# A change to a kernel

A Trainium2 kernel in raw Bass. Each change is traced through the code before it is run; then its result is given, and at the end why.

## The inputs

From the reference program:

~~~python
D_MODEL = 1024
BATCH = 1
SEQ = 512
DEPTH = 1
HEAD_DIM = 64
ROPE_THETA = 10000.0
RMS_EPS = 1e-6
NEG_INF = -1e30
Q_BLOCK = 64
A_HEADS = 8
IDX_HEADS = 8
IDX_DIM = 32
DSA_TOPK_MAX = 256
B_HEADS = 8
B_KV_HEADS = 2
B_GROUP = B_HEADS // B_KV_HEADS
CMP_LEN = 32
CMP_STRIDE = 16
CMP_HIDDEN = 128
SLC_LEN = 64
SLC_TOPN = 16
WINDOW = 512
N_GROUPS = 4
EXPERTS_PER_GROUP = 8
N_EXPERTS = N_GROUPS * EXPERTS_PER_GROUP
TOP_K_INNER = 2
D_EXPERT = 256
MOE_BLOCK = 256
IN_SPLITS = (A_HEADS * HEAD_DIM, HEAD_DIM, HEAD_DIM, IDX_HEADS * IDX_DIM, IDX_DIM, IDX_HEADS,
             B_HEADS * HEAD_DIM, 6 * B_KV_HEADS * HEAD_DIM, 3 * B_HEADS, D_MODEL, D_MODEL)
IN_WIDTH = sum(IN_SPLITS)
SPLIT_POINTS = tuple(int(v) for v in np.cumsum(IN_SPLITS)[:-1])
DEPTH_2 = 2
MIX_WIDTH = D_MODEL
ATT_WIDTH = MIX_WIDTH // 2
FOURIER_WIDTH = MIX_WIDTH - ATT_WIDTH
N_HEADS = 8
HEAD_DIM_2 = ATT_WIDTH // (2 * N_HEADS)
V_HEAD_DIM = 2 * HEAD_DIM_2
N_FGROUPS = 4
Q_BLOCK_2 = 128
def setup_inputs(seed=0):
    out = dict(first_inputs(seed))
    for name, value in second_inputs(seed + 1).items():
        if name != "x":
            out[name + "_2"] = value
    return out
def setup_inputs(seed=0):
    import zlib
    import numpy as np
    out = dict(_drawn_inputs(seed))
    spreads = {}
    factors = {'pe_k': 8.0,
     'b_group': 8.0,
     'b_expert': 8.0,
     'norm_final': 2.699,
     'ln_in_g_2': 5.126,
     'ln_in_b_2': 3.022,
     'subln_g_2': 38.45,
     'b_f_2': 34.529,
     'ln1_g_2': 3.953,
     'ln1_b_2': 3.587,
     'ln2_g_2': 3.871,
     'ln2_b_2': 10.131}
    for name, (base, spread) in spreads.items():
        noise = np.random.default_rng([zlib.crc32(name.encode()), seed]).standard_normal(out[name].shape)
        drawn = base * np.exp(spread * noise) if base else spread * noise
        out[name] = jnp.asarray(drawn.astype(out[name].dtype))
    for name, factor in factors.items():
        out[name] = (out[name] * factor).astype(out[name].dtype)
    return out
~~~

## The kernel

This version passes the check below. Parts that the changes do not touch are left out, as marked.

~~~python
from contextlib import ExitStack
import math
import numpy as np
import concourse.bass as bass
from concourse import mybir
F32 = mybir.dt.float32
F32R = mybir.dt.float32r
I32 = mybir.dt.int32
U32 = mybir.dt.uint32
ALU = mybir.AluOpType
ACT = mybir.ActivationFunctionType
AX = mybir.AxisListType.X
P = 128
S = 512
D = 1024
NT = S // P
TOPK = 128
NEXP = 32
CAP = 64
NOVER = 15
TCOLS = 48
BIG = 1e30
NOROW = 2048
ALPHA = (2.0 * 2) ** 0.25
SC32 = 32.0 ** -0.5
LAM = [0.8 - 0.6 * math.exp(-0.3 * l) for l in range(2)]
RAW = 4
HL = 3
QA, KA, VA, QI, KI, WI, QB, KVB, GB = 0, 512, 576, 640, 896, 928, 936, 1448, 2216
LINE, LINE_AT = 512, 64
class Memory:
    def __init__(self, nc):
        self.nc, self.n = nc, 0
        self.base = (nc.sbuf_base + 63) // 64 * 64
        self.size = (nc.sbuf_usable_end - self.base) // 32 * 8
        self.pos = 0
    def place(self, dt, *dims):
        n = int(np.prod(dims))
        if dt == F32R and n >= 128:
            self.line()
        t = self.nc.alloc_sbuf_tensor_at(f"m{self.n}", [P, n], dt, offset=self.base + 4 * self.pos)
        self.n += 1
        self.pos += (n + 7) // 8 * 8
        assert self.pos <= self.size, (self.pos, self.size)
        ap = t[:, :]
        if len(dims) == 2:
            ap = ap.rearrange("p (a b) -> p a b", a=dims[0])
        elif len(dims) == 3:
            ap = ap.rearrange("p (a b c) -> p a b c", a=dims[0], b=dims[1])
        return ap
    def line(self):
        while (self.base + 4 * self.pos - LINE_AT) % LINE:
            self.pos += 8
    def f(self, *dims):
        return self.place(F32, *dims)
    def r(self, *dims):
        return self.place(F32R, *dims)
class Chain:
    def __init__(self, e, sem, n=0):
        self.e, self.sem, self.n = e, sem, n
    def wait(self, back=0):
        if self.n > back:
            self.e.wait_ge(self.sem, self.n - back)
    def inc(self, inst):
        inst.then_inc(self.sem, 1)
# ... lines 66 to 76 stand in the diff
        for c in cols:
            for k in range(0, kt, ks):
                chunks.append((v[:, k:k + ks, c:c + cw], ks, cw))
                if k + 2 * ks <= kt:
                    twins[len(chunks) - 1] = v[:, k:k + 2 * ks, c:c + cw]
    add("proj", io["w_in"], 8, 2, range(0, 2240, 448), 448)
    add("gates", io["w_in"], 8, 4, range(2240, 4288, 256), 256)
    for c in range(0, 1024, 256):
        add("branch", io["w_br_a"], 4, 4, [c], 256)
        add("branch", io["w_br_b"], 4, 4, [c], 256)
    add("wout", io["w_out"], 8, 2, (0, 512), 512)
    for x in range(NEXP + 1):
        if x < NEXP:
            add(f"up{x}", io["w_gate_up"][x], 8, 2, [0], 512, "(p k) n -> p k n")
        if x > 0:
            add(f"down{x - 1}", io["w_down"][x - 1], 2, 1, [0], 1024, "(p k) n -> p k n")
    for l in range(2):
        for n, c in enumerate((0, 512, 1024, 256, 768, 1280, 1536, 1792)):
            add(f"mix{l}", io["w_in_2"][l], 8, 4, [c], 256)
        add(f"dft{l}", io["c_dft"], 4, 2, [0], 512)
        wo = io["w_o_2"][l].rearrange("(k p) n -> p k n", p=P)
        at[f"wo{l}"] = len(chunks)
        for c in (0, 512):
            for k in (4, 6, 0, 2):
                chunks.append((wo[:, k:k + 2, c:c + 512], 2, 512))
        at[f"gu{l}"] = len(chunks)
        for f in range(0, 2816, 256):
            add("_", io["w_gu_2"][l], 8, 4, [f], 256)
            add("_", io["w_gu_2"][l], 8, 4, [2816 + f], 256)
        wd = io["w_down_2"][l].rearrange("(k p) n -> p k n", p=P)
        at[f"dn{l}"] = len(chunks)
        for q, (kq, fq) in enumerate(DN_FIRST):
# ... lines 109 to 119 stand in the diff
def raw_places(n, first, end, kinds):
    loads, place, held, landed = [], [], {}, {}
# ... lines 122 to 130 stand in the diff
            continue
        cells = PAIRS[(i - first) // 2 % len(PAIRS)] if first <= i < end else SINGLES[(i - passed) % RAW]
        loads.append((i, cells, max((held[c] for c in cells if c in held), default=None)))
        landed[cells[0]] = landed.get(cells[0], 0) + 1
        for c in cells:
            held[c] = i
            place.append((c, cells[0], 16 * landed[cells[0]]))
            i += 1
    return loads, place, landed
def halves_places(n, apart, whole):
    place, before, last, r = [], [], {}, 0
    for i in range(n):
        if i in whole:
            place.append(None)
            before.append(None)
            continue
        s = HL if i in apart else r % HL
        r += i not in apart
        place.append(s)
        before.append(last.get(s))
        last[s] = i
    return place, before
def build_program(nc, io):
    with ExitStack() as ctx:
        sems = {}
        goes_on = {
            "ya0": ("x0", 16), "ya1": ("x1", 16), "ya2": ("x2", 16), "ya3": ("x3", 16),
            "ya4": ("gs0", 80), "ya5": ("gs1", 80), "h22": ("gs0", 64), "h23": ("gs1", 64), "ya6": ("gs2", 64), "ya7": ("gs3", 64), "h20": ("gl0", 64), "h21": ("gl1", 64),
            "g2": ("g1", 16), "wf": ("g1", 32), "gF": ("pos", 16), "bf": ("pos", 32), "gL": ("pe", 32), "gO": ("pe", 64),
            "wr": ("w1k", 16), "sg": ("w1k", 48), "br": ("w1v", 16), "c1": ("w1v", 48), "x": ("invf", 16), "gD": ("invf", 32), "tr_hp": ("const", 8),
            "lp": ("w2", 48), "out": ("x0", 32),
            "m_s": ("at_s", 96), "m_m": ("at_m", 96), "m_x": ("at_x", 96), "m_r": ("at_r", 48), "m_t": ("at_t", 96), "m_h": ("at_h", 48),
            "m_l": ("at_l", 48), "m_pv": ("at_pv", 48), "tr_v": ("at_p", 96), "tr_h1": ("aq_dup", 5), "jb_mm": ("aq_tr", 13),
            "jb_hi": ("aq_hi", 0), "jb_lo": ("aq_lo", 13), "m_o": ("at_oh", 8), "qk0_h": ("at_ol", 8), "qk0_l": ("cq_tr", 4),
            "n_y": ("cq_n", 4), "m_f": ("ix_rope", 50),
            "mo_ac": ("ix_acc", 27), "mo_ah": ("ix_hi", 9), "mo_al": ("ix_lo", 9), "mo_at": ("ix_dup", 9), "mo_dn": ("ix_s", 24),
            "mo_si": ("ix_relu", 24), "mo_th": ("ix_rope", 18), "mo_tl": ("ix_tr", 9), "mo_tt": ("cp_tr", 4), "mo_y": ("cp_hid", 2),
            "n_s": ("cp_dup", 4), "n_h": ("cp_w2", 4), "n_l": ("cp_w1", 2), "spl_h": ("gns", 1), "spl": ("rt_sin", 2), "w_mm": ("pj_a", 10),
            "w_h": ("pj_v", 10), "w_l": ("gt_sig", 16), "uc_h": ("mc", 2), "uc_l": ("n1_xn", 4), "uf_h": ("cp2", 2), "uf_l": ("ptc", 2),
            "fold": ("cm", 4),
            "lam": ("cp_k", 12), "lam_v": ("cp_x", 8), "lam_x": ("c_exp", 1), "subg": ("cg", 1), "toe": ("cq_s", 4), "f_pair": ("cp_v", 8),
            "f_sum": ("sc0", 4), "f_xn": ("lg", 1),
            "da_s": ("mg_v", 40), "da_hi": ("mg_x1", 8), "da_lo": ("n2_x", 8),
            "ff_s": ("tk", 99), "ff_u": ("rq_v", 0), "ff_h": ("cv", 10), "ff_l": ("ve0", 0),
        }
        products = [("pj", 15), ("gt", 8), ("mg", 8), ("wout", 6)]
        for l in range(2):
            products += [(f"fh{l}", 1), (f"k{l}", 1), (f"wo{l}", 6), (f"fg{l}", 1), (f"dn{l}", 1)]
        for i, (name, _) in enumerate(products):
            goes_on["mm_" + name] = ("mm", sum(n for _, n in products[:i]))
        goes_on.update({"mm_gate1": ("mm_gate0", 10), "mm_up1": ("mm_up0", 11), "res_dn0": ("res_wo0", 8), "res_wo1": ("res_wo0", 26),
                        "res_dn1": ("res_wo0", 34)})
        met = {}
        def sem(name):
            name = goes_on.get(name, (name,))[0]
            if name not in sems:
                sems[name] = ctx.enter_context(nc.semaphore("s_" + name))
            return sems[name]
        def at(name, n=0):
            return sem(name), goes_on.get(name, (name, 0))[1] + n
        M = Memory(nc)
        ti = M.place(I32, 96)
        bank = [ctx.enter_context(nc.psum_tensor(f"b{i}", [P, 512], F32)) for i in range(8)]
# ... lines 194 to 200 stand in the diff
        ATT = {"at_s": 96, "at_m": 96, "at_x": 96, "at_r": 48, "at_t": 96, "at_h": 48, "at_l": 48, "at_p": 96}
        for cell, a, m in ((20, "at_s", "m_s"), (22, "at_m", "m_m"), (24, "at_x", "m_x"), (26, "at_r", "m_r"), (18, "at_t", "m_t"), (16, "at_h", "m_h"), (28, "at_l", "m_l"), (30, "at_p", "tr_v")):
            goes_on[f"w_raw{cell}"] = (a, ATT[a])
            goes_on[m] = (a, ATT[a] + 16 * landed[cell])
        for c, cell in enumerate((4, 6, 8, 10, 12, 14)):
            goes_on[f"w_held{c}"] = (f"w_raw{cell}", 16 * landed[cell])
        def halved_by(i):
            assert i not in WHOLE
            return i + 1 if i < CH["up0"] else i + 1 - len(WHOLE)
        ident = M.f(P)
        zeros = M.f(256)
        mneg = M.f(4)
        eps = M.f(4)
        raw2 = [M.f(2, 1024) for _ in range(2)]
        raw = [x[:, i, :] for x in raw2 for i in range(2)]
        DUP = [M.f(512) for _ in range(2)]
        ring0 = M.pos
        whi = [M.r(1024) for _ in range(HL)]
        wlo = [M.r(1024) for _ in range(HL)]
        FX = M.pos
        PJ = M.f(4, 2240)
        RT = M.f(12, 128)
        RTr = [RT[:, i, :].rearrange("p (t d) -> p t d", t=4) for i in range(12)]
        SN, CS, NSN, NCS = RTr[4], RTr[5], RTr[6], RTr[7]
        Mc = M.f(512)
        DM = M.f(3, 512)
        PTC = [M.f(512) for _ in range(2)]
        BD = M.f(2, 2, 128)
        invf = M.f(32)
        posf = M.f(4)
        M8 = M.f(3, 8)
        GNS = M.f(4, 24)
        M.line()
        AT0 = M.pos
        TM = M.f(4, 1024)
        TM1 = M.pos
        HThi, HTlo = M.r(8, 512), M.r(8, 512)
        HT1 = M.pos
        X = M.f(4, 1024)
        XN1 = [PJ[:, t, 0:1024] for t in range(4)]
        g1, scr1 = PJ[:, 0, 1024:2048], PJ[:, 1, 1024:2048]
        st1 = M.f(16)
        M.pos = HT1
        AC = M.f(3, 512)
        KQ = M.pos
        kI = M.r(512)
        qI = [M.r(512) for _ in range(2)]
        hI = [M.r(512) for _ in range(2)]
        RL = [TM[:, 2, 0:512], TM[:, 3, 0:512], TM[:, 2, 512:1024], TM[:, 3, 512:1024]]
        GS = [M.f(512) for _ in range(4)]
        W1 = [M.f(16, 128) for _ in range(2)]
        TG = M.f(4, 512)
        KV2 = [M.f(512), M.f(512)]
        Zt = M.f(16, 64)
        hid = M.f(2, 64)
        kcT = M.f(2, 64)
        w2 = M.f(3, 64)
        peT = M.f(2, 16)
        CM = TM[:, 0, 512:640]
        CMv = CM.rearrange("p (t n) -> p t n", t=4)
# ... lines 261 to 269 left out
        QS.append(M.f(512))
# ... lines 271 to 342 left out
        raw += [x[:, i, :] for x in raw2[2:] for i in range(2)]
# ... lines 344 to 366 left out
        QT, KT = (CThi[:, 0:4, :], CTlo[:, 0:4, :]), (CThi[:, 4:8, :], CTlo[:, 4:8, :])
        VV = M.f(4, 8, 64)
        UF = (M.r(4, 512), M.r(4, 512))
        PT0 = M.pos
        PT2 = [M.f(4, 256) for _ in range(4)]
        EE0 = M.pos
        EE = [[M.f(512) for _ in range(4)] for _ in range(2)]
        WC = (M.r(2, 512), M.r(2, 512))
        UC = (M.r(4, 2), M.r(4, 2))
        sm2 = M.f(4, 64)
        e8 = M.f(3, 8)
        M.line()
        UU0 = M.pos
        UU = M.f(4, 512)
        SQ = M.f(512)
        OO = DUP
        AB = (NHlo[:, 0:4, :], NHlo[:, 4:8, :])
        M.pos = PT0
        c1, wf = M.f(256), M.f(512)
        M.pos = EE0 + 2048
        C1s, wfR = (M.r(256), M.r(256)), (M.r(512), M.r(512))
        M.pos = EE0
        gO, bO = M.f(1024), M.f(1024)
        M.pos = LAY
        FR = M.f(22, 512)
        DA = [None, (M.r(11, 256), M.r(11, 256))]
        DA[0] = (M.r(11, 256), M.r(11, 256))
        XS = M.pos
        SL = [M.f(512) for _ in range(2)]
        M.pos = XS
        WT = M.f(6, 256)
        M.pos = UU0
        gD, bD = M.f(1024), M.f(1024)
        M.pos = UU0
        SA = M.f(11, 256)
        assert M.pos <= M.size
        M.pos = XS
        whi.append(M.r(1024))
        wlo.append(M.r(1024))
        EV = DUP
        Hs = X1
        def meet(e):
            met[e] = met.get(e, 0) + 4
            e.drain().then_inc(sem("meet"), 1)
            e.wait_ge(sem("meet"), met[e])
        def view(x, i):
            _, a, b = chunks[i]
            return x[:, 0:a * b].rearrange("p (a b) -> p a b", a=a)
        def flat(x, i):
            return x[:, 0:chunks[i][1] * chunks[i][2]]
        def load_chunks(e, first, end):
            for i, cells, before in LOADS:
                if not first <= i < end:
                    continue
                if cells is None:
                    l, c = (0 if i < CH["dn1"] else 1), down_at(i)[1]
                    e.wait_ge(*at("w_used", CH[f"dn{l}"]))
                    if c >= 4:
                        e.wait_ge(*at("ff_u", 22 * l + 22))
                    for kk in range(chunks[i][1]):
                        e.dma_start(held_rows(c, kk), halves_of(chunks[i][0], kk)).then_inc(sem(f"w_held{c}"), 16)
# ... lines 428 to 433 stand in the diff
                    e.wait_ge(*at("w_used", CH["up0"]))
                elif GATED <= cells[0] < RING:
                    e.wait_ge(*at("mg_v", 40))
                elif cells[0] >= TAIL:
                    e.wait_ge(*at("w_used", CH["wout"]))
                if len(cells) == 1:
                    e.dma_start(view(raw[cells[0]], i), chunks[i][0]).then_inc(sem(f"w_raw{cells[0]}"), 16)
                else:
                    _, a, b = chunks[i]
                    d = raw2[cells[0] // 2].rearrange("p a b -> p (a b)").rearrange("p (a b) -> p a b", a=2 * a)
                    e.dma_start(d, twins[i]).then_inc(sem(f"w_raw{cells[0]}"), 16)
        def down_at(i):
            return divmod(i - CH["dn0"] if i < CH["mix1"] else i - CH["dn1"], 6)
        def held_chunk(c):
            if c < 4:
                return WH[c // 2][:, 4 * (c % 2):4 * (c % 2) + 4, 256:512]
            return WT[:, 4 * (c - 4):min(4 * (c - 4) + 4, 6), :]
        def held_rows(c, kk):
            return held_chunk(c)[:, 2 * kk:2 * kk + 2, :]
        def halves_of(w, kk):
# ... lines 454 to 473 stand in the diff
        halved = {"hi": 0, "lo": 0}
        def hi_to(e, n):
            while halved["hi"] < n:
                i = halved["hi"]
                halved["hi"] += 1
                if i in WHOLE:
                    continue
                source_in(e, i)
                if HB[i] is not None:
                    e.wait_ge(*at("w_used", HB[i] + 1))
                if i == CH["mix1"]:
                    e.wait_ge(*at("w_lo", halved_by(i - 1)))
                e.activation(split(whi[HX[i]], i), source(i), ACT.Copy).then_inc(sem("w_hi"), 1)
        def lo_to(e, n):
            while halved["lo"] < n:
                i = halved["lo"]
                halved["lo"] += 1
                if i in WHOLE:
                    continue
                e.wait_ge(*at("w_hi", halved_by(i)))
                e.tensor_tensor(split(wlo[HX[i]], i), source(i), fr(split(whi[HX[i]], i)), ALU.subtract).then_inc(sem("w_lo"), 1)
        def chunk(e, i):
            e.wait_ge(*at("w_lo", halved_by(i)))
            return view(whi[HX[i]], i), view(wlo[HX[i]], i)
        def landed_chunk(e, i):
            cell, of, n_landed = RX[i]
            e.wait_ge(*at(f"w_raw{of}", n_landed))
            return view(raw[cell], i)
        def mm3(e, out, xh, xl, yh, yl, start, stop):
            e.matmul(out, xh, yh, start=start, stop=False, skip_group_check=True)
            e.matmul(out, xh, yl, start=False, stop=False, skip_group_check=True)
            return e.matmul(out, xl, yh, start=False, stop=stop, skip_group_check=True)
        def gemm_tail(e, name, units, xhi, xlo, banks, behind):
            w = []
            for t in range(NT):
                sl = slice(t * P, t * P + P)
                for n, (i, ks) in enumerate(units):
                    if t == 0:
                        w.append(chunk(e, i))
                    hi, lo = w[n]
                    for kk, k in enumerate(ks):
                        end = n == len(units) - 1 and kk == len(ks) - 1
                        m = mm3(e, bank[banks[t]][:, :], xhi[:, k, sl], xlo[:, k, sl], hi[:, kk, :], lo[:, kk, :], False, end)
                    if t == 3:
                        m.then_inc(sem("w_used"), 1)
                if t < 3:
                    m.then_inc(sem("mm_" + name), 1)
                behind(t)
        def gemm_tok(e, name, c0, xhi, xlo, kt, width, banks, free, after=None, tail=0, behind=None, head=0):
            for j in range(len(banks)):
                last = tail if j == len(banks) - 1 else 0
                for s in range(0 if j else head, kt // 2 - last):
                    i = c0 + j * (kt // 2) + s
                    hi, lo = chunk(e, i)
                    for kk in range(2):
                        k = 2 * s + kk
                        for t in range(NT):
                            if k == 0:
                                free(e, j, t)
                            sl = slice(t * P, t * P + P)
# ... lines 534 to 547 left out
        def gemm_feat(e, name, c0, xhi, xlo, kt, bs, free, after=None):
# ... lines 549 to 562 left out
        def feat_halves(e, name, c0, xhi, xlo, bs, u, amid):
            w = []
            for half in range(2):
                c = slice(256 * half, 256 * half + 256)
                e.wait_ge(*at("tr_lo", 8 * u + 4 * half + 4))
                for f, k in [(f, k) for q in range(2) for f in range(2) for k in range(4 * q, 4 * q + 4)] if half == 0 else [(f, k) for k in range(8) for f in range(2)]:
                    if half == 0 and f == 0 and k % 4 == 0:
                        w.append(chunk(e, c0 + k // 4))
# ... lines 571 to 593 left out
        def turn_dve(e, u, t, hi, lo, banks):
            for g in range(2):
# ... lines 596 to 598 left out
                e.tensor_tensor(l, pv, fr(h), ALU.subtract).then_inc(sem("tr_lo"), 1)
# ... lines 600 to 624 left out
        def gained_lo(e, n, t, hi, lo):
            for g in ((0, 1) if t < 3 else (1, 0)):
# ... lines 627 to 633 left out
                e.tensor_tensor(l, EV[g].rearrange("p (k n) -> p k n", k=4), fr(h), ALU.subtract).then_inc(sem("tr_lo"), 1)
# ... lines 635 to 664 left out
        def ln_root(e, u, t):
            e.wait_ge(*at("ln_st", 4 * u + t + 1))
            e.tensor_tensor(ln_r[:, t:t + 1], ln_n[:, t:t + 1], eps[:, 0:1], ALU.pow).then_inc(sem("ln_rs"), 1)
# ... lines 668 to 682 left out
        def vector_layer_norm(e, n, before, hi, lo, chunk_to, banks):
            for t in range(NT):
                before(e, t)
# ... lines 686 to 705 left out
        def gpsimd_layer_norm(e, n, hi):
            for t in range(NT):
                ln_root(e, n, t)
# ... lines 709 to 776 left out
        def tensor_norm1(e):
            e.wait_ge(*at("const", 8))
            w = []
            def first_products(t):
                e.wait_ge(*at("tr_lo", 2 * t + 2))
                sl = slice(t * P, t * P + P)
                for s in range(HEAD):
                    if t == 0:
                        w.append(chunk(e, CH["proj"] + s))
# ... lines 786 to 812 left out
        def rope(e, c, x, nh, half, cs, sn, tm):
# ... lines 814 to 823 left out
            c.inc(e.tensor_tensor(x1, tmp[0], tmp[1], ALU.subtract))
# ... lines 825 to 870 left out
        def vector_index(e, i):
# ... lines 872 to 896 left out
            if i == 13:
                e.wait_ge(*at("mc", 2))
                for qt in (1, 2, 3):
                    d = slice(qt * P, qt * P + P)
                    e.wait_ge(*at("ix_acc", 21 + qt))
                    e.tensor_tensor(AC[:, qt - 1, d], AC[:, qt - 1, d], Mc[:, 384:512], ALU.subtract).then_inc(sem("ix_acc"), 1)
# ... lines 903 to 1037 left out
        def vector_block_scores(e):
# ... lines 1039 to 1049 left out
            c.inc(e.tensor_tensor(SCf, SCf, cf(0).unsqueeze(2).broadcast_to([P, 32, 31]), ALU.subtract))
# ... lines 1051 to 1231 left out
        for r in range(4):
            for br_ in range(2):
                branches.append((4 + r, 1 + 2 * (r // 2) + br_, 4 + r, br_ == 0, br_ == 1, (r // 2, r % 2) if br_ == 0 else None, (1 + br_) * 8 + 2 * r))
# ... lines 1235 to 1338 left out
        def scalar_attention(e):
            for i in range(NB + 5):
# ... lines 1341 to 1355 left out
                if pr is not None:
# ... lines 1357 to 1361 left out
        def vector_attention(e):
            for p in range(2):
                att_turned(e, p)
            for i in range(NB + 6):
# ... lines 1366 to 1368 left out
                if pr is not None:
                    (oh, ol), r = att_o(pr)
                    e.wait_ge(*at("at_oh", pr + 1))
                    e.tensor_tensor(ol[:, r, :], bank[OBK][:, :], fr(oh[:, r, :]), ALU.subtract).then_inc(sem("at_ol"), 1)
# ... lines 1373 to 1396 left out
        def gpsimd_attention(e):
            for i in range(NB + 1):
# ... lines 1399 to 1402 left out
                if 0 <= k < NB:
                    b, qt, w, x = att_tile(k)
                    gate = branches[b][6]
                    for h in range(2):
                        c = 2 * x + h
                        e.wait_ge(*at("at_r", k + 1))
                        e.tensor_scalar(Ebuf[h][x][:, 0:w], Ebuf[h][x][:, 0:w], sm[:, 2, c:c + 1],
                                        1.0 if gate is None else GNS[:, qt, gate + h:gate + h + 1], ALU.mult, ALU.mult).then_inc(sem("at_p"), 1)
# ... lines 1411 to 1462 left out
        def vector_merge(e):
            c0 = CH["branch"]
            for i in range(4):
# ... lines 1466 to 1469 left out
                for f in range(2):
# ... lines 1471 to 1481 left out
                    c.inc(e.tensor_tensor(MTlo[:, k, :], MM[f][:, 0, :], fr(MThi[:, k, :]), ALU.subtract))
# ... lines 1483 to 1528 left out
        def gained(e, j, t):
            h = slice(64 * j, 64 * j + 64)
            view = lambda x: x.rearrange("q (p k) -> q p k", k=8)[:, h, :]
            e.wait_ge(*at("mg_x1", 4 * j + t + 1))
            e.tensor_tensor(XN2[t].rearrange("q (k p) -> q p k", k=8)[:, h, :], view(X1[:, t, :]), view(g2), ALU.mult).then_inc(sem("n2_x"), 1)
# ... lines 1534 to 1594 left out
        def vector_route(e):
# ... lines 1596 to 1644 left out
            c.inc(e.tensor_tensor(dm, m2, m1, ALU.subtract))
            c.inc(e.tensor_tensor(r3(10, 4), gl, bc(gx, 4), ALU.subtract))
# ... lines 1647 to 1680 left out
        def vector_crowded(e):
# ... lines 1682 to 1698 left out
            c.inc(e.tensor_tensor(cex, cur, ovn, ALU.subtract))
            assert cur is s_b
# ... lines 1701 to 2023 left out
        def vector_over(e, j):
            for g in range(2):
                h, l = [x[:, 4 * g:4 * g + 4, :] for x in XTO[j % 2]]
                e.wait_ge(*at("ov_th", 2 * j + g + 1))
                e.tensor_tensor(l, bank[4 + g][:, :].rearrange("p (k n) -> p k n", k=4), fr(h), ALU.subtract).then_inc(sem("ov_tl"), 1)
            for s in range(6):
                e.wait_ge(*at("ov_wh", 6 * j + s + 1))
                e.tensor_tensor(OWR[s % 2][1], OW[s % 2], fr(OWR[s % 2][0]), ALU.subtract).then_inc(sem("ov_wl"), 1)
                if s == 3:
# ... lines 2033 to 2035 left out
                    e.tensor_tensor(ATO[1], bank[6][:, 0:256].rearrange("p (k n) -> p k n", k=2), fr(ATO[0]), ALU.subtract).then_inc(sem("ov_al"), 1)
# ... lines 2037 to 2121 left out
        def gpsimd_final(e):
            for t in range(NT):
                ln_root(e, 0, t)
# ... lines 2125 to 2153 left out
        by_mm = {j: sum(k not in by_used for k in order[:n + 1]) for n, j in enumerate(order)}
        jbank = {j: (int(j[1]) if j[0] == "D" else {"M": 0, "B": 1, "Y": 2}.get(j[0], 7)) for j in order}
        by_act = {j: sum(k[0] in "VQKUCD" for k in order[:n + 1]) for n, j in enumerate(order)}
        by_dve = {j: sum(k[0] in "QKCDMBY" for k in order[:n + 1]) for n, j in enumerate(order)}
        NJ, NJA, NJD = [x[order[-1]] for x in (by_mm, by_act, by_dve)]
        def between(s):
            return [j for j in JOBS.get(s, []) if s < NST and j[0] in "MBY"]
        def filling(s):
            return [j for j in JOBS.get(s, []) if j not in between(s) and j not in ("M3", "B3")]
# ... lines 2163 to 2172 left out
        def bank_free(e, l, j, s):
# ... lines 2174 to 2177 left out
            else:
                before = [k for k in order[:order.index(j)] if jbank[k] == 7]
                if before:
                    job_left(e, l, before[-1])
                else:
                    e.wait_ge(*at("qk0_l", 4 * l + 4))
        def block_job(e, l, j, halfway):
            kind, n = j[0], int(j[1])
            first = n % 2 == 0
            c0 = CH[f"mix{l}"] + BLK[f"{kind}{n - n % 2}"]
            o = lb(l)[jbank[j]]
            for tt in range(2 if kind == "V" else 1):
                for s in range(2):
                    if (tt if kind == "V" else s) == 1 and (kind != "V" or s == 0):
                        halfway()
                    hi, lo = chunk(e, c0 + s)
                    for kk in range(4):
                        k = 4 * s + kk
                        if kind == "V":
# ... lines 2197 to 2201 left out
                    if not first and s == 0 and (kind != "V" or tt == 1):
                        m.then_inc(sem("w_used"), 1)
            return m
        def tensor_job(e, l, j, s=0, halfway=no_wait):
            kind, n = j[0], int(j[1])
            o = lb(l)[jbank[j]]
            bank_free(e, l, j, s)
            if kind in "VQKU":
                m = block_job(e, l, j, halfway)
            elif kind == "Y":
# ... lines 2212 to 2215 left out
            elif kind == "C":
# ... lines 2217 to 2221 left out
            elif kind == "D":
# ... lines 2223 to 2228 left out
            elif kind == "M":
# ... lines 2230 to 2236 left out
            if j in by_used:
                m.then_inc(sem("w_used"), 2 if kind == "D" else 1)
            else:
                m.then_inc(sem("jb_mm"), 1)
        def scalar_job(e, l, j):
            kind, n = j[0], int(j[1])
            o = lb(l)[jbank[j]]
            if kind not in "VQKUCD":
                return
            job_done(e, l, j)
            if kind == "V":
                m = e.activation(VV[:, 2 * (n % 2):2 * (n % 2) + 2, 4 * (n // 2):4 * (n // 2) + 4, :],
                                 o[:, :].rearrange("p (t h d) -> p t h d", t=2, h=4), ACT.Copy)
            elif kind == "Q":
                m = e.activation(QT[0][:, n, :], o[:, :], ACT.Copy, scale=qsc[:, n:n + 1])
            elif kind == "K":
                m = e.activation(KT[0][:, n, :], o[:, :], ACT.Copy)
            elif kind == "U":
                e.activation(UC[0][:, n, :], o[:, 0:2], ACT.Copy).then_inc(sem("uc_h"), 1)
                m = e.activation(UU[:, n, :], o[:, :], ACT.Copy)
            elif kind == "C":
# ... lines 2258 to 2263 left out
        def vector_job(e, l, j):
            kind, n = j[0], int(j[1])
            o = lb(l)[jbank[j]]
            if kind in "UV":
                return
            if kind in "QKCD":
# ... lines 2270 to 2272 left out
            if kind == "Q":
                m = e.scalar_tensor_tensor(out=QT[1][:, n, :], in0=o[:, :], scalar=qsc[:, n:n + 1], in1=fr(QT[0][:, n, :]), op0=ALU.mult, op1=ALU.subtract)
            elif kind == "K":
                m = e.tensor_tensor(KT[1][:, n, :], o[:, :], fr(KT[0][:, n, :]), ALU.subtract)
            elif kind == "C":
                m = e.tensor_tensor(AB[1][:, n, :], o[:, :], fr(AB[0][:, n, :]), ALU.subtract)
            elif kind == "D":
                m = e.scalar_tensor_tensor(out=CTlo[:, 4 + n, :], in0=o[:, :], scalar=bfc[:, 4 + n:5 + n], in1=fr(CThi[:, 4 + n, :]), op0=ALU.add, op1=ALU.subtract)
            elif kind == "Y":
                e.wait_ge(*at("bf", 16 * (l + 1)))
                m = e.scalar_tensor_tensor(out=bfc[:, 4:8], in0=o[:, 0:8:2], scalar=1.0 / math.sqrt(S), in1=bfc[:, 0:4], op0=ALU.mult, op1=ALU.add)
            elif kind == "M":
# ... lines 2285 to 2436 left out
        def vector_normed(e, l, p):
            e.wait_ge(*at("n_h", 4 * l + p + 1))
            e.tensor_tensor(CTlo[:, p, :], OO[p % 2], fr(CThi[:, p, :]), ALU.subtract).then_inc(sem("n_l"), 1)
# ... lines 2440 to 2443 left out
        def vector_mixer(e, l):
# ... lines 2445 to 2458 left out
            for x in range(2):
                e.wait_ge(*at("qk0_h", 4 * l + x + 1))
                e.scalar_tensor_tensor(out=QT[1][:, x, :], in0=lb(l)[4 + x][:, :], scalar=qsc[:, x:x + 1], in1=fr(QT[0][:, x, :]),
                                       op0=ALU.mult, op1=ALU.subtract).then_inc(sem("qk0_l"), 1)
# ... lines 2463 to 2465 left out
            e.tensor_tensor(C1s[1], c1, fr(C1s[0]), ALU.subtract).then_inc(sem("spl"), 2)
            e.wait_ge(*at("spl_h", 2 * l + 2))
            e.tensor_tensor(wfR[1], wf, fr(wfR[0]), ALU.subtract).then_inc(sem("spl"), 2)
            e.wait_ge(*at("lam_x", l + 1))
            c.inc(e.tensor_tensor(lamb[:, 4:5], lamb[:, 3:4], lamb[:, 2:3], ALU.subtract))
            c.wait()
            e.tensor_scalar(lamb[:, 5:6], lamb[:, 4:5], -LAM[l], None, ALU.add).then_inc(sem("lam"), 1)
            for x in range(2, 4):
                e.wait_ge(*at("qk0_h", 4 * l + x + 1))
                e.tensor_tensor(KT[1][:, x - 2, :], lb(l)[4 + x][:, :], fr(KT[0][:, x - 2, :]), ALU.subtract).then_inc(sem("qk0_l"), 1)
            for cs in range(2):
                e.wait_ge(*at("w_h", 2 * l + cs + 1))
                e.tensor_tensor(WC[1][:, cs, :], lb(l)[4 + cs][:, :], fr(WC[0][:, cs, :]), ALU.subtract).then_inc(sem("w_l"), 1)
# ... lines 2479 to 2481 left out
            for s in range(NST + 3):
# ... lines 2483 to 2485 left out
                if 11 <= s < 15:
                    e.wait_ge(*at("uf_h", 4 * l + s - 10))
                    e.tensor_tensor(UF[1][:, s - 11, :], UU[:, s - 11, :], fr(UF[0][:, s - 11, :]), ALU.subtract).then_inc(sem("uf_l"), 1)
# ... lines 2489 to 2504 left out
                if s == 13:
                    e.wait_ge(*at("w_lo", halved_by(c0 + 17)))
# ... lines 2507 to 2524 left out
        def gpsimd_mixer(e, l):
            c0 = CH[f"mix{l}"]
            for s in range(NST):
                if 1 <= s <= 12:
                    i = c0 + 5 + s
                    e.wait_ge(*at("w_hi", halved_by(i)))
                    e.wait_ge(*at("w_lo", halved_by(i) - 1))
                    e.wait_ge(*at("m_s", 4 * (NST * l + s) + 1))
                    e.tensor_tensor(flat(wlo[HX[i]], i), flat(raw[RX[i][0]], i), fr(flat(whi[HX[i]], i)), ALU.subtract).then_inc(sem("w_lo"), 1)
                if 9 <= s < 13:
# ... lines 2535 to 2538 left out
                    e.tensor_tensor(UC[1][:, g, :], u[:, 0:2], fr(UC[0][:, g, :]), ALU.subtract).then_inc(sem("uc_l"), 1)
# ... lines 2540 to 2643 left out
        def tensor_down(e, l):
# ... lines 2645 to 2653 left out
            for q in range(7):
# ... lines 2655 to 2660 left out
                for c in range(6):
# ... lines 2662 to 2668 left out
                    for kk in range(chunks[c0 + 6 * q + c][1]):
# ... lines 2670 to 2679 left out
            for x in range(2):
                for c in (3, 4, 5):
                    hi, lo = w[c - 3]
                    for kk in range(chunks[c0 + 36 + c][1]):
# ... lines 2684 to 2691 left out
        def scalar_ffn(e, l):
            for i in range(11):
# ... lines 2694 to 2706 left out
                hi_to(e, min(c0 + 3 + HL, len(chunks)))
# ... lines 2708 to 2763 left out
        def down_sum(e, l, q, t, j, n, before, op):
            d, b = Hs[:, t, 512 * j:512 * j + 512], bank[swapped(l, DOWN_BANKS[q])[t % 2]][:, :]
            if before == 0:
                e.wait_ge(*at("ln_ov", 8 * l + 4 + t + 1))
                e.scalar_tensor_tensor(out=d, in0=d, scalar=ALPHA, in1=b, op0=ALU.mult, op1=op).then_inc(sem(f"res_dn{l}"), 1)
            else:
                e.wait_ge(*at(f"res_dn{l}", before))
# ... lines 2771 to 2781 left out
        def down_sums(e, l, q):
# ... lines 2783 to 2794 left out
            elif q == 3:
                for t in (0, 1):
                    down_sum(e, l, q, t, 1, 9 + t, 5 + t, ALU.subtract)
# ... lines 2798 to 2802 left out
            elif q == 5:
                for t in (2, 3):
                    down_sum(e, l, q, t, 1, 11 + t, 5 + t, ALU.subtract)
# ... lines 2806 to 2816 left out
        def vector_down(e, l):
            c0, u = CH[f"dn{l}"], 2 + 2 * l
            for p in range(42):
                q, c = divmod(p, 6)
                lo_to(e, c0 + p + 1)
                if 1 <= q <= 5 and c >= 3:
                    k0, k1 = DOWN_PARTS[c - 3]
                    ah, al = DA[(q + 1) % 2]
                    e.wait_ge(*at("da_hi", 15 * l + 3 * (q - 1) + c - 2))
                    e.tensor_tensor(al[:, k0:k1, :], down_block(q + 1)[:, k0:k1, :], fr(ah[:, k0:k1, :]), ALU.subtract).then_inc(sem("da_lo"), 1)
                if c == 2 and q >= 1:
                    down_sums(e, l, q - 1)
                if (q, c) == (5, 4):
                    ln_shift(e, u, 0)
                    ln_shift(e, u, 1)
                elif (q, c) == (6, 4):
                    if l == 0:
                        gained_hi(e, 2, 0, NHhi)
                        gained_lo(e, 2, 0, NHhi, NHlo)
                    else:
                        e.wait_ge(*at("gD", 64))
                        for t in (0, 1):
                            ln_gain(e, 4, t, gD)
                            ln_offset_dve(e, 4, t, bD)
            if l == 0:
                lo_to(e, CH["mix1"] + 1)
                gained_hi(e, 2, 1, NHhi)
                gained_lo(e, 2, 1, NHhi, NHlo)
            down_last(e, l, 2)
            ln_shift(e, u, 2)
            if l == 0:
                lo_to(e, CH["mix1"] + 2)
            down_last(e, l, 3)
            ln_shift(e, u, 3)
            for t in (2, 3):
                if l == 0:
                    gained_dve(e, 2, t, DOWN_TURN)
                    gained_hi(e, 2, t, NHhi)
                    gained_lo(e, 2, t, NHhi, NHlo)
                else:
                    ln_gain(e, 4, t, gD)
                    ln_offset_dve(e, 4, t, bD)
            if l == 0:
                lo_to(e, CH["mix1"] + 4)
        def gpsimd_ffn(e, l):
            for k in range(22):
                j = k % 11
                if k >= 11:
                    c = Chain(e, *at("da_s", 44 * l + 4 * j))
                    a11, a21, a12, a22 = FR[:, j, 0:256], FR[:, j, 256:512], FR[:, k, 0:256], FR[:, k, 256:512]
                    e.wait_ge(*at("ff_u", 22 * l + k + 1))
                    c.inc(e.tensor_tensor(SA[:, j, :], a21, a22, ALU.subtract))
                    c.wait()
                    c.inc(e.tensor_tensor(a21, a11, a21, ALU.subtract))
                    c.wait()
                    c.inc(e.tensor_tensor(a11, SA[:, j, :], a11, ALU.subtract))
                e.wait_ge(*at("ff_h", 22 * l + k + 1))
                if k == 11:
                    e.wait_ge(*at("ln_ov", 8 * l + 8))
                ah, al = DA[k < 11]
                e.tensor_tensor(al[:, j, :], FR[:, k, 0:256], fr(ah[:, j, :]), ALU.subtract).then_inc(sem("ff_l"), 1)
                if k >= 11:
                    e.wait_ge(*at("ff_l", 22 * l + k + 1))
                    c.wait()
                    c.inc(e.tensor_tensor(a12, a12, a11, ALU.add))
            gpsimd_down(e, l)
# ... lines 2883 to 2899 stand in the diff
                else:
                    ln_offset_pool(e, 4, t, bD)
            ln_root(e, u, 2)
            ln_root(e, u, 3)
            if l == 0:
                gained_pool(e, 2, 2, NHhi)
            else:
                for t in (2, 3):
                    ln_offset_pool(e, 4, t, bD)
        def sync_out(e):
            ov = io["out"].rearrange("(t p) n -> p t n", p=P)
            for t in range(NT):
                e.wait_ge(*at("ln_og", t + 1))
                e.wait_ge(*at("ln_ov", 16 + t + 1))
                e.dma_start(ov[:, t, :], Hs[:, t, :]).then_inc(sem("out"), 16)
            e.wait_ge(*at("out", 16 * NT))
        def tensor_program(e):
            tensor_norm1(e)
            tensor_proj(e)
            tensor_attention(e)
            tensor_merge(e)
            tensor_route(e)
            tensor_experts(e)
            over(e, tensor_over)
            tensor_final(e)
            for l in range(2):
                tensor_mixer(e, l)
                tensor_wo(e, l)
                tensor_ffn(e, l)
        def scalar_program(e):
            scalar_norm1(e)
            scalar_proj(e)
            scalar_attention(e)
            scalar_merge(e)
            scalar_route(e)
            scalar_experts(e)
            over(e, scalar_over)
            scalar_final(e)
            for l in range(2):
                scalar_mixer(e, l)
                scalar_wo(e, l)
                scalar_ffn(e, l)
        def vector_program(e):
            vector_norm1(e)
            vector_proj(e)
            vector_attention(e)
            vector_merge(e)
            vector_route(e)
            vector_experts(e)
            over(e, vector_over)
            vector_final(e)
            for l in range(2):
                vector_mixer(e, l)
                vector_wo(e, l)
                vector_ffn(e, l)
        def gpsimd_program(e):
            gpsimd_constants(e)
            gpsimd_norm1(e)
            gpsimd_proj(e)
            gpsimd_attention(e)
            gpsimd_route(e)
# ... lines 2961 to 2968 left out
        def sync_program(e):
# ... lines 2970 to 2974 left out
            load_chunks(e, CH["mix0"] + RAW, len(chunks))
# ... lines 2976 to 3013 left out
def kernel(**inputs):
# ... lines 3015 to 3018 left out
    io = {n: nc.dram_tensor("in_" + n, a.shape, mybir.dt.from_np(a.dtype), kind="ExternalInput").ap() for n, a in arrays.items()}
    io["out"] = nc.dram_tensor("out_y", (S, D), F32, kind="ExternalOutput").ap()
# ... lines 3021 to 3023 left out
~~~

## The check

Each version is built for the chip and then run in the instruction-level simulator with its race detector on. The run must end, and the outputs must be finite and agree with the reference within bounds. A version can fail by a data race, a semaphore race, a deadlock, NaN or inf, wrong values, a read of memory that it has not written, or a refusal by the build. The simulator fills memory that was never written with NaN and refuses most reads of bytes that still belong to an earlier tile. The race detector takes semaphore waits and drains, with what follows from them, as order. Queue order serves between TensorE's matmuls and transposes, except in the row-tile case below; on another engine it does not order a compute instruction's write after an earlier compute instruction's read, whatever the distance. It also counts as data races, when nothing orders them, two engines on one PSUM bank and 32-partition quadrant, reads included; two matmuls from different row tiles of one tiling mode into one bank and quadrant; and two Pool instructions in which different Q7 cores both read or both write the same 16 partitions, the cores being counted from each operand's start partition. A wait on an engine's compute instruction covers its earlier compute instructions. Most reads of SBUF or PSUM bytes last written under another tensor's name are refused, padding included.

## Change 1, to the kernel above

~~~diff
--- before.py
+++ after.py
@@ -66,11 +66,10 @@
         self.n += 1
 def fr(ap):
     return ap.bitcast(F32)
-DN_FIRST = ((1, 0), (0, 0), (0, 1), (1, 1), (1, 1), (0, 1), (1, 0))
-DN_KIND = ("raw", "held", "sum", "sum", "raw", "pair", "sum")
-DN_SECOND = {2: (0, 1), 3: (1, 1), 5: (1, 1), 6: (1, 0)}
+DN_FIRST = ((1, 0), (0, 0), (0, 1), (1, 1), (1, 1), (0, 0), (1, 0))
+DN_KIND = ("raw", "held", "sum", "sum", "raw", "less", "sum")
 def weight_chunks(io):
-    chunks, at, twins, kinds, added = [], {}, {}, {}, {}
+    chunks, at, twins, kinds = [], {}, {}, {}
     def add(name, w, kt, ks, cols, cw, rows="(k p) n -> p k n"):
         at.setdefault(name, len(chunks))
         v = w.rearrange(rows, p=P)
@@ -109,11 +108,8 @@
             for c in range(6):
                 k, n = 11 * kq + 2 * c, min(2, 11 - 2 * c)
                 kinds[len(chunks)] = DN_KIND[q]
-                if q in DN_SECOND:
-                    k2, f2 = DN_SECOND[q]
-                    added[len(chunks)] = wd[:, 11 * k2 + 2 * c:11 * k2 + 2 * c + n, 512 * f2:512 * f2 + 512]
                 chunks.append((wd[:, k:k + n, 512 * fq:512 * fq + 512], n, 512))
-    return chunks, at, twins, kinds, added
+    return chunks, at, twins, kinds
 SINGLES = [(0,), (1,), (2,), (3,)]
 TAIL, GATED, RING, MERGED, GAINS = 4, 10, 16, 22, 30
 PAIRS = [(4, 5), (6, 7), (8, 9), (30, 31), (10, 11), (12, 13), (14, 15), (0, 1), (2, 3), (16, 17), (18, 19), (20, 21), (22, 23), (24, 25), (26, 27), (28, 29)]
@@ -122,9 +118,8 @@
     i = passed = 0
     while i < n:
         kind = kinds.get(i, "raw")
-        if kind in ("held", "sum"):
-            if kind == "held":
-                loads.append((i, None, None))
+        if kind == "held":
+            loads.append((i, None, None))
             place.append(None)
             i += 1
             passed += 1
@@ -194,7 +189,7 @@
         H2 = nc.dram_tensor("s_h2", [S, D], F32).ap()
         GT = nc.dram_tensor("s_gt", [16, P, S], F32).ap()
         Y2 = nc.dram_tensor("s_y2", [2 * S, D], F32).ap()
-        chunks, CH, twins, KIND, ADDED = weight_chunks(io)
+        chunks, CH, twins, KIND = weight_chunks(io)
         WHOLE = range(CH["up0"], CH["mix0"])
         LOADS, RX, landed = raw_places(len(chunks), CH["up0"], CH["mix0"], KIND)
         HX, HB = halves_places(len(chunks), (CH["gu0"], CH["mix1"], CH["gu1"]), WHOLE)
@@ -428,6 +423,8 @@
                     continue
                 if before in WHOLE:
                     e.wait_ge(*at("w_used", before + 1))
+                elif KIND.get(before) == "sum":
+                    e.wait_ge(*sum_at(before))
                 elif before is not None:
                     e.wait_ge(*at("w_lo", halved_by(before)))
                 elif RING <= cells[0] < GAINS:
@@ -454,20 +451,22 @@
             return w[:, kk, :].rearrange("p (h n) -> p h n", h=2)
         def held_in(i):
             l, (q, c) = (0 if i < CH["dn1"] else 1), down_at(i)
-            n = chunks[i][1]
-            if q == 1:
-                return at(f"w_held{c}", 16 * n * (l + 1))
-            return at(f"w_sum{c}", 16 * ((3 * n + 1) * l + (n if q == 2 else 2 * n if q == 3 else 3 * n + 1)))
+            return at(f"w_held{c}", 16 * chunks[i][1] * (l + 1))
+        def sum_at(i):
+            l, (q, c) = (0 if i < CH["dn1"] else 1), down_at(i)
+            return at("w_sum", 24 * l + 6 * {2: 0, 3: 1, 5: 2, 6: 3}[q] + c + 1)
         def source(i):
-            if RX[i] is None:
+            if KIND.get(i) in ("held", "sum"):
                 return held_chunk(down_at(i)[1])
             return flat(raw[RX[i][0]], i)
         def split(x, i):
             x = flat(x, i)
-            return x.rearrange("p (r n) -> p r n", n=256) if RX[i] is None else x
+            return x.rearrange("p (r n) -> p r n", n=256) if KIND.get(i) in ("held", "sum") else x
         def source_in(e, i):
-            if RX[i] is None or i in ADDED:
+            if KIND.get(i) == "held":
                 e.wait_ge(*held_in(i))
+            elif KIND.get(i) in ("sum", "less"):
+                e.wait_ge(*sum_at(i))
             else:
                 cell, of, n_landed = RX[i]
                 e.wait_ge(*at(f"w_raw{of}", n_landed))
@@ -2883,17 +2882,25 @@
             meet(e)
         def gpsimd_down(e, l):
             c0, u = CH[f"dn{l}"], 2 + 2 * l
-            for q, before in ((2, 1), (3, 2), (6, 3)):
+            for q in (2, 3, 5, 6):
+                if q == 6:
+                    ln_root(e, u, 0)
+                    ln_root(e, u, 1)
                 for c in range(6):
-                    e.wait_ge(*at("w_lo", halved_by(c0 + 6 * before + c)))
-                    for kk in range(chunks[c0 + 6 * q + c][1]):
-                        e.dma_start(held_rows(c, kk), halves_of(ADDED[c0 + 6 * q + c], kk), accum_op=ALU.add).then_inc(sem(f"w_sum{c}"), 16)
-            for c in range(6):
-                cell, of, n_landed = RX[c0 + 30 + c]
-                e.wait_ge(*at(f"w_raw{of}", n_landed))
-                e.dma_start(view(raw[cell], c0 + 30 + c), ADDED[c0 + 30 + c], accum_op=ALU.add).then_inc(sem(f"w_sum{c}"), 16)
-            ln_root(e, u, 0)
-            ln_root(e, u, 1)
+                    i = c0 + 6 * q + c
+                    cell, of, n_landed = RX[i]
+                    x = flat(raw[cell], i).rearrange("p (r n) -> p r n", n=256)
+                    e.wait_ge(*at(f"w_raw{of}", n_landed))
+                    if q in (2, 3):
+                        e.wait_ge(*at("w_lo", halved_by(i - 6)))
+                    elif q == 5:
+                        e.wait_ge(*at("w_lo", halved_by(i - 12)))
+                    if q == 5:
+                        e.tensor_tensor(x, held_chunk(c), x, ALU.subtract).then_inc(sem("w_sum"), 1)
+                    else:
+                        if q == 6:
+                            e.wait_ge(*sum_at(i - 6))
+                        e.tensor_tensor(held_chunk(c), held_chunk(c), x, ALU.add).then_inc(sem("w_sum"), 1)
             for t in (0, 1):
                 if l == 0:
                     gained_pool(e, 2, t, NHhi)
~~~

### Trace

**Step 1. Hunks in order.**
- `DN_FIRST[5]` goes from (0,1) to (0,0). Kind "pair" becomes "less", and `DN_SECOND` and `added` go away.
- `raw_places`: only "held" chunks skip a raw cell. "sum" chunks now take single cells 0 to 3.
- `load_chunks`: a cell whose previous chunk is "sum" waits `sum_at(before)`.
- `held_in` keeps only the q = 1 count. `sum_at` counts on one new semaphore `w_sum`. `source`, `split` and `source_in` choose by kind.
- `gpsimd_down`: accumulating DMAs become 24 Pool `tensor_tensor` instructions per layer over `held_chunk` and raw cells. `ln_root(e, u, 0)` and `(1)` move in front of q = 6.

**Step 2. Are the values the same?** Call the weight quadrants B(k,f). Before: held = B00 at q1, +B01 at q2, +B11 at q3, +B10 at q6. The pair at q5 was B01+B11. After: q2 loads (0,1) and adds it; q3 loads (1,1) and adds it; q6 loads (1,0) and adds it. At q5 `e.tensor_tensor(x, held_chunk(c), x, ALU.subtract)` gives (B00+B01+B11) − B00 = B01+B11. The values agree apart from fp32 rounding of the last bits.

**Step 3. Shapes and layout.** For c = 0, n = 2: x is 1024 elements viewed as [P,4,256], and `held_chunk(0)` is WH[0][:, 0:4, 256:512], also [P,4,256]. For c = 3: rows 4:8. For c = 5: n = min(2, 11−10) = 1, so x is [P,2,256] and WT[:, 4:6, :] is [P,2,256]. Row order: `held_rows` puts matrix row kk, half h at row 2kk+h, and the flat view puts it there too. For "less", `split` on `whi` gives the 3-D view but `source(i)` gives the flat raw cell, or does it? `split` tests ("held","sum") and `source` tests the same pair, so "less" is flat on both sides and "sum" is 3-D on both sides. This closes.

**Step 4. Legality.** GpSimd works on SBUF only here. `raw2` and `WT` are `M.f`. WH is defined in left-out lines, but the q1 load issued through `load_chunks` writes it without a cast, and the Trainium skill's DMA page says an HWDGE DMA cannot cast and that a float32r destination is a cast; so `held_chunk` is read as fp32. All operands start at partition 0, so each Q7 core keeps its own sixteen partitions.

**Step 5. Count of `w_sum`.** Pool issues q = 2,3,5,6 with c = 0..5, one increment each. Layer 0: q2 c0 gives 1, q3 c0 gives 7, q5 c2 gives 15, q6 c5 gives 24. Layer 1 ends at 48. `sum_at` gives 24l + 6·index + c + 1, the same numbers. There is one incrementing engine, so no other increment can meet a wait. No `goes_on` entry in view names `w_sum`.

**Step 6. Order on the held memory.** q2 c writes held after `w_lo` of i−6 = q1 c; Vector's subtraction there waited for `w_hi`, so both readers are covered. q3 waits `w_lo` of q2 c, whose ScalarE read waited for `sum_at`; this orders Pool's own earlier write too. q5 waits `w_lo` of i−12 = q3 c, so it reads the finished sum. q6 waits `sum_at(i-6)`, q5's read of the same held chunk, and q3's halving was already waited for. The Pool same-engine hazard that the GPSIMD page warns of does not arise, since each reuse has a wait.

**Step 7. Order on raw cells.** Numbering cell users inside a layer: q0 is 0–5, q2 6–11, q3 12–17, q4 18–23, q5 24–29, q6 30–35. The previous user is four back. User 10 (q2 c4) waits `sum_at` of q2 c0. User 30 (q6 c0) follows user 26 (q5 c2), kind "less": it waits `w_lo`, which follows hi, which follows the Pool write of x. User 34 follows 30: `sum_at` of q6 c0. The mix1 chunk 36 follows 32, again `sum_at`. Each last reader is covered.

**Step 8. Can the loads and sums lock up early?** q2 c0 on Pool needs its load and `w_lo` of q1 c0. Sync issues held loads before q2 loads, and those wait only for `w_used` and `ff_u`, reached before the down products. q3 c0 needs `w_lo` of q2 c0, whose hi needs `w_sum` 1. Sync at user 18 waits for `sum_at` of user 14 (q3 c2), needing `w_lo` of q2 c2. Every dependency points back in chunk order.

**Step 9. The moved roots.** Vector at (5,4) has done `lo_to` through q5 c4, then runs `ln_shift(e, u, 0)`, which may need the roots. Pool reaches the roots after all of q5. q5 c5 is user 29, behind user 25 (q5 c1), `w_lo` at p = 31: done. Had the roots stayed behind q6, user 33 would need `w_lo` of q5 c5, at p = 35, after `ln_shift`. The new position avoids that cycle.

**Step 10. The reverse danger.** Now hi of q6 c0 needs `w_sum`, which sits behind `ln_root` and so behind `ln_st` 4u+1 and 4u+2. Vector finishes rows 0 and 1 by the call for q4 at (5,2), before any q6 halving. If ScalarE produces `ln_st` and first runs `hi_to` into q6, the two would block. ScalarE's down loop and the writer of `ln_st` are left out, so this is not decided by printed lines.

**Step 11. The gained rows.** `gained_pool` for t = 0 now follows q6's sums, while Vector at (6,4) runs `gained_hi` for t = 0. q6 c0..c3 need loads behind q5 c2..c5, with `w_lo` through p = 35; c4 and c5 need only sums of q6 c0 and c1. Vector has passed p = 35 by (6,4), so no cycle. WT is reused by `whi[3]` for mix1 only after `w_lo` of the last down chunk, by the `CH["mix1"]` wait in `hi_to`, and that follows the Pool sum.

**Step 12. Weighing.** Values, shapes, counts and memory order all close. The riskiest new access is Pool's in-place write of the q5 raw cell, closed by `e.wait_ge(*sum_at(i))` in `source_in` and the `w_lo` wait of the next load. What remains is a possible deadlock around `ln_st` and ScalarE's lead in unseen lines. The forecast is a pass, with deadlock as the likeliest alternative.

Verdict before the run: it passes the check (chance of passing: 73 in 100).

### Result

The version passed the check. It also gave the right result on a Trainium2 chip.

## Why change 1 passed

A near version deadlocked:

~~~text
DeadlockException: Deadlock detected!
simulate(): machine quiescent with 25 timeline(s) still parked — deadlock:
  core 0 I-11546: parked on SemWait { wait: SyncWait { sync_type: semaphore, id: 107, ant_name: Some("s_w_lo"), wait_mode: sem_ge_imm, wait_value: Some(158), wait_reg: None }, receive_overhead_ns: 29 }
  core 0 I-17560: parked on SemWait { wait: SyncWait { sync_type: semaphore, id: 241, ant_name: Some("s_ln_nm"), wait_mode: sem_ge_imm, wait_value: Some(9), wait_reg: None }, receive_overhead_ns: 8 }
[cut]
~~~

From that version to this one:

~~~diff
--- before.py
+++ after.py
@@ -2884,4 +2884,7 @@
             c0, u = CH[f"dn{l}"], 2 + 2 * l
             for q in (2, 3, 5, 6):
+                if q == 6:
+                    ln_root(e, u, 0)
+                    ln_root(e, u, 1)
                 for c in range(6):
                     i = c0 + 6 * q + c
@@ -2899,6 +2902,4 @@
                             e.wait_ge(*sum_at(i - 6))
                         e.tensor_tensor(held_chunk(c), held_chunk(c), x, ALU.add).then_inc(sem("w_sum"), 1)
-            ln_root(e, u, 0)
-            ln_root(e, u, 1)
             for t in (0, 1):
                 if l == 0:
~~~

The weak place is where Pool computes the two roots. The passing version calls `ln_root(e, u, 0)` and `ln_root(e, u, 1)` under `if q == 6:`, ahead of the q = 6 sums; the near version calls them after all sums.

From the printed chunk lists, `CH["up0"]` is 52, `CH["mix0"]` 244 and `CH["dn0"]` 314. So `s_w_lo` at 158 is the halving of chunk 349, q = 5, c = 5. `s_ln_nm` at 9 matches 4u + 1 with u = 2, row 0 of layer 0.

Vector halves through c = 4 at (5, 4), reaching 157, then runs `ln_shift(e, u, 0)`. The step from root to `s_ln_nm` is in left-out lines. In the near version the root stands behind q = 6 on Pool. There c = 3 waits for its load, and that load reuses the raw cell of q = 5, c = 5, so it waits for 158. Only Vector, once past the shift, supplies 158. The message does not say which engine waits on 158.

With the roots first, nothing before them needs 158: the last load ahead of them, q = 5, c = 5, needs only the halving of q = 5, c = 1. The rule comes from the code's in-order streams and waits; the message shows the parked values.

The trace in hindsight. Step 9 decided it: it named the cycle that the near version met, user 33 waiting for q5 c5 at p = 35 behind `ln_shift`. Recounted, user 33 is q6 c3, four users after 29.

Step 10's doubt, ScalarE running ahead into q6 before `ln_st`, rested on left-out lines, as did its claim about when Vector finishes rows 0 and 1; the pass settles that no such lock occurs. Step 4's fp32 reading of WH was an inference from the load, and the build accepted the operands. Step 12 named Pool's raw-cell write as riskiest and did not mention the root placement there, though step 9 had closed it.

To carry over. When DMA accumulations become compute instructions on an in-order engine that also feeds a normalisation, follow each new wait through buffer reuse to the engine that releases it. Check that this engine does not first wait for a result queued behind the new instructions.
